# A change to a kernel

A Trainium2 kernel in raw Bass. Each change is traced through the code before it is run; then its result is given, and at the end why.

## The inputs

From the reference program:

~~~python
D_MODEL = 1024
BATCH = 1
SEQ = 1024
DEPTH = 2
DEC_BATCH = 8
DEC_SEQ = 1
PAST_LEN = 256
PAGE_SIZE = 128
HEAD_DIM = 64
A_HEADS = (D_MODEL // 2) // HEAD_DIM
A_WIDTH = A_HEADS * HEAD_DIM
IDX_HEADS = 8
IDX_DIM = 64
TOPK_MAX = 256
Q_BLOCK = 128
B_GDIM = 64
B_GROUPS = (D_MODEL // 2) // B_GDIM
B_WIDTH = B_GROUPS * B_GDIM
CHUNK = 128
C_HDIM = 64
C_HEADS = D_MODEL // C_HDIM
DECAY_LORA = 64
AAA_LORA = 64
MV_LORA = 32
N_EVEN = (DEPTH + 1) // 2
N_ODD = DEPTH // 2
N_VRES = max(N_ODD - 1, 0)
ALPHA = (2 * DEPTH) ** 0.25
BETA = (8 * DEPTH) ** -0.25
LN_EPS = 1e-5
GN_EPS = 64e-5
EVEN_SIZES = (A_WIDTH, A_WIDTH, A_WIDTH, IDX_HEADS * IDX_DIM, IDX_DIM, IDX_HEADS, A_WIDTH, B_WIDTH, B_WIDTH, B_WIDTH)
EVEN_IN = sum(EVEN_SIZES)
EVEN_SPLIT = tuple(sum(EVEN_SIZES[: i + 1]) for i in range(len(EVEN_SIZES) - 1))
kernel_name = "dsa_gmlp_rwkv7_deepnorm_hybrid_step"
F32 = jnp.float32
~~~

The reference program's inputs, by name, type and shape:

~~~text
x_prompt: float32 [1, 1024, 1024]
x_sample: float32 [8, 1, 1024]
cache_k: float32 [1, 20, 128, 8, 64]
cache_v: float32 [1, 20, 128, 8, 64]
cache_idx_k: float32 [1, 20, 128, 64]
state_wkv: float32 [1, 8, 16, 64, 64]
state_shift: float32 [1, 8, 1024]
page_table: int32 [8, 2]
ln_g: float32 [2, 1024]
ln_b: float32 [2, 1024]
e_w_in: float32 [1, 1024, 4168]
e_w_out: float32 [1, 1024, 1024]
b_ws: float32 [1, 8, 128, 128]
b_bs: float32 [1, 8, 128]
b_ln_g: float32 [1, 512]
b_ln_b: float32 [1, 512]
c_mu: float32 [1, 6, 1024]
c_w_in: float32 [1, 4, 1024, 1024]
c_w0: float32 [1, 1024]
c_w1: float32 [1, 1024, 64]
c_w2: float32 [1, 64, 1024]
c_a0: float32 [1, 1024]
c_a1: float32 [1, 1024, 64]
c_a2: float32 [1, 64, 1024]
c_v0: float32 [0, 1024]
c_v1: float32 [0, 1024, 32]
c_v2: float32 [0, 32, 1024]
c_kk: float32 [1, 1024]
c_ka: float32 [1, 1024]
c_rk: float32 [1, 16, 64]
c_lnx_g: float32 [1, 1024]
c_lnx_b: float32 [1, 1024]
c_w_out: float32 [1, 1024, 1024]
~~~

## The kernel

This version passes the check below. Parts that the changes do not touch are left out, as marked.

~~~python
from contextlib import ExitStack, contextmanager
import numpy as np
import concourse.bass as bass
from concourse import mybir
F32 = mybir.dt.float32
BF16 = mybir.dt.bfloat16
I32 = mybir.dt.int32
ALU = mybir.AluOpType
ACT = mybir.ActivationFunctionType
AX = mybir.AxisListType
P = 128
D = 1024
KD = D // P
T = 1024
# ... lines 15 to 25 left out
EVEN_IN = COL_GB + AW
# ... lines 27 to 30 left out
    def __init__(self, eng, sem, first=0):
        self.eng, self.sem, self.n = eng, sem, first
# ... lines 33 to 57 left out
    def sem(name):
        mine.append(nc.alloc_semaphore(prefix + name))
        return mine[-1]
# ... lines 61 to 72 left out
def phase_even_in(nc, g, xT):
    with ExitStack() as c:
        sb = lambda n, s, d=F32: c.enter_context(nc.sbuf_tensor(n, s, d))
        sem = phase_semaphores(nc, c, "")
# ... lines 77 to 146 left out
        def evacuate(eng, copy, done, parity):
            for n, (si, t) in enumerate(order):
# ... lines 149 to 154 left out
                copy(stage[0:rows(t), n % NB, 0:cw], ps[n % NB][0:rows(t), 0:cw]).then_inc(done, 1)
# ... lines 156 to 165 left out
        def _(act):
            evacuate(act, nc.scalar.copy, ev_a, 1)
# ... lines 168 to 182 left out
def phase_sample_scores(nc, g, xT, score_s, lrow, room):
    with ExitStack() as c:
        sb = lambda n, s, d=F32: c.enter_context(nc.sbuf_tensor(n, s, d))
        sem = phase_semaphores(nc, c, "")
# ... lines 187 to 254 left out
        def _(dve):
# ... lines 256 to 260 left out
            link(nc.vector.tensor_tensor(heads(qi_s[:]), heads(qi_s[:]), ki_s[:].unsqueeze(1).broadcast_to([DB, H, HD]), ALU.mult))
# ... lines 262 to 269 left out
            for b in range(DB):
                link(nc.vector.tensor_tensor(prod[:].rearrange("p g (h d) -> p g h d", h=H),
                                             ic[:, b].unsqueeze(2).broadcast_to([P, 2, H, HD]),
                                             heads(qib[:, b]).unsqueeze(1).broadcast_to([P, 2, H, HD]), ALU.mult))
# ... lines 274 to 276 left out
            link(nc.vector.tensor_tensor(ix[:], ix[:], wib[:].unsqueeze(2).broadcast_to([P, DB, 2, H]), ALU.mult))
            nc.vector.tensor_reduce(sc[:], ix[:], AX.X, ALU.add).then_inc(scored, 1)
            for b in range(DB):
                link(nc.vector.tensor_tensor(prod[:], kc[:, b], qb[:, b].unsqueeze(1).broadcast_to([P, 2, AW]), ALU.mult))
# ... lines 281 to 312 left out
        def _(act):
            act.dma_start(w[:], g["e_w_in"][:, COL_GA:COL_GA + AW].rearrange("(k p) n -> p k n", p=P)).then_inc(w_in, 16)
            for t in range(NT + 1):
# ... lines 316 to 322 left out
                nc.scalar.copy(stage[:, t % 4, 0:m], ps_ga[t % 3][:, 0:m]).then_inc(ga_read, 1)
# ... lines 324 to 328 left out
def phase_index(nc, g, xT, qT, kT, score, score_s):
    with ExitStack() as c:
        sb = lambda n, s, d=F32: c.enter_context(nc.sbuf_tensor(n, s, d))
        sem = phase_semaphores(nc, c, "")
# ... lines 333 to 467 left out
        def _(act):
            n = 0
            for kind, m in groups:
                act.wait_ge(pe_done, n + 1)
                if kind == "ki":
                    for h in range(2):
                        r = slice(h * HD, (h + 1) * HD)
                        ins = nc.scalar.copy(kiT[r, h, m * AW:(m + 1) * AW], ps[n % NB][r])
# ... lines 476 to 478 left out
                nc.scalar.copy(blocks(kind, m)[1], ps[n % NB][:]).then_inc(act_done, 1)
# ... lines 480 to 490 left out
            for q, (s, t) in enumerate(rest):
# ... lines 492 to 495 left out
                if is_gate[s]:
# ... lines 497 to 500 left out
                    nc.scalar.copy(stage[:, q % 4, 0:m], ps[n % NB][:, 0:m]).then_inc(act_done, 1)
                else:
                    nc.scalar.copy(stage[:, q % 4, 0:m], ps[n % NB][:, 0:m]).then_inc(act_done, 1)
# ... lines 504 to 560 left out
def phase_attend(nc, g, qT, kT, score):
    with ExitStack() as c:
        sb = lambda n, s, d=F32: c.enter_context(nc.sbuf_tensor(n, s, d))
        sem = phase_semaphores(nc, c, "")
# ... lines 565 to 579 left out
        ps_s = [c.enter_context(nc.psum_tensor(f"at_pss{i}", [P, T], F32)) for i in range(2)]
        ps_t = [c.enter_context(nc.psum_tensor(f"at_pst{i}", [P, AW], F32)) for i in range(2)]
        ps_o = [c.enter_context(nc.psum_tensor(f"at_pso{i}", [P, AW], F32)) for i in range(2)]
# ... lines 583 to 621 left out
        def _(pe):
# ... lines 623 to 635 left out
            def attend_values(u):
# ... lines 637 to 641 left out
                for n in groups_of(u):
                    _, k0, m = tg[n]
                    pe.wait_ge(ev, n + 1)
                    for j in range(m):
                        last = nc.tensor.matmul(ps_o[i % 2][:, h * HD:(h + 1) * HD], pT[:, n % 4, j * P:(j + 1) * P],
                                                v[:, k0 + j, h * HD:(h + 1) * HD], start=(k0 + j == 0), stop=(k0 + j == i))
                    last.then_inc(pv, 1)
            for u, (i, h) in enumerate(units):
# ... lines 650 to 653 left out
                for s0, w in pieces(keys_of(i)):
                    last = nc.tensor.matmul(ps_s[u % 2][:, s0:s0 + w], qT[:, h // 2, i * P:(i + 1) * P], kz[:, h, s0:s0 + w],
# ... lines 656 to 665 left out
        def _(act):
# ... lines 667 to 674 left out
            for h in range(0, H, 2):
                nc.scalar.copy(kz[0:HD, h], kT[0:HD, h // 2]).then_inc(kz_a, 1)
# ... lines 677 to 685 left out
        def _(dve):
            link = Chain(dve, link_v)
            def finish(i):
# ... lines 689 to 695 left out
                link(nc.vector.tensor_tensor(o[:, i % 2].rearrange("p (h d) -> p h d", h=H),
                                             ps_o[i % 2][:].rearrange("p (h d) -> p h d", h=H),
                                             rden[:, a:b].unsqueeze(2).broadcast_to([P, H, HD]), ALU.mult))
# ... lines 699 to 708 left out
            for u, (i, h) in enumerate(units):
# ... lines 710 to 714 left out
                nc.vector.tensor_tensor_reduce(s[:, u % 2, 0:n], ps_s[u % 2][:, 0:n], bias[:, u % 2, 0:n], 1.0, -HUGE,
# ... lines 716 to 724 left out
class SampleAttend:
    def __init__(self, nc, g, score_s, lrow, sb, sem, ident, ps, ps_back):
# ... lines 727 to 734 left out
        self.ps_p, self.ps_v, self.ps_o = ps[:, 0:2 * H * DB], ps[:, 2 * H * DB:2 * H * DB + DB * 8], ps_back
# ... lines 736 to 754 left out
    def logits(self, dve):
# ... lines 756 to 759 left out
        link(nc.vector.tensor_tensor(lrow[:], lrow[:], self.score_s[0:DB, 0:SKEYS].unsqueeze(1).broadcast_to([DB, H, SKEYS]), ALU.add))
        link(nc.vector.tensor_reduce(mx[:], lrow[:], AX.X, ALU.max))
        nc.vector.tensor_tensor(lrow[:], lrow[:], mx[:].unsqueeze(2).broadcast_to([DB, H, SKEYS]), ALU.subtract).then_inc(self.shifted, 1)
    def shares(self, dve):
# ... lines 764 to 767 left out
        nc.vector.tensor_tensor(lrow[:], lrow[:], den[:].unsqueeze(2).broadcast_to([DB, H, SKEYS]), ALU.mult).then_inc(self.probs, 1)
    def own_value(self, dve):
# ... lines 770 to 773 left out
        self.link(nc.vector.tensor_tensor(self.vp[:].rearrange("p (h d) -> p h d", h=H), self.v_s[:].rearrange("p (h d) -> p h d", h=H),
                                          self.lrow[:, :, PAST:PAST + 1].broadcast_to([DB, H, HD]), ALU.mult))
# ... lines 776 to 782 left out
    def gate(self, dve, out):
        dve.wait_ge(self.back, 1)
        self.link(self.nc.vector.tensor_tensor(out, self.ps_o[0:DB, :], self.vp[:], ALU.add))
# ... lines 786 to 803 left out
    def turn_back(self, pe):
        pe.wait_ge(self.oT_d, 1)
        for ct in range(4):
            last = self.nc.tensor.transpose(self.ps_o[0:DB, ct * P:(ct + 1) * P], self.oT[:, ct, :], self.ident[:])
# ... lines 808 to 811 left out
def phase_gate_out(nc, g, score_s, lrow, x_of):
    with ExitStack() as c:
        sb = lambda n, s, d=F32: c.enter_context(nc.sbuf_tensor(f"go_{n}", s, d))
        sem = phase_semaphores(nc, c, "go_")
# ... lines 816 to 833 left out
        ps_s = c.enter_context(nc.psum_tensor("go_pss", [P, AW], F32))
# ... lines 835 to 839 left out
        tr, srcT_d, mm, y_d, link_v, var_d, rstd_d = (sem(n) for n in ("tr", "srcT_d", "mm", "y_d", "link", "var_d", "rstd_d"))
        stored, bv_out = [sem(f"stored{i}") for i in range(2)], sem("bv_out")
        side = SampleAttend(nc, g, score_s, lrow, sb, sem, ident, ps_s, ps_x)
# ... lines 843 to 970 left out
        def _(act):
            for s in range(NT + 4):
# ... lines 973 to 980 left out
                if 1 <= s <= LAST + 1:
                    t = s - 1
                    m = rows(t)
                    for half in range(2):
# ... lines 985 to 987 left out
                        nc.scalar.copy(srcT[:, t % 2, half * 4:half * 4 + 4, 0:m],
# ... lines 989 to 995 left out
        def _(pool):
            nc.gpsimd.memset(nhalf[:], -0.5).then_inc(half_d, 1)
            pool.wait_ge(half_d, 1)
            for s in range(NT + 4):
# ... lines 1000 to 1008 left out
                if s >= 3:
                    t = s - 3
                    m, k = rows(t), t % 2
                    pool.wait_ge(var_d, t + 1)
                    nc.gpsimd.tensor_tensor(rstd[0:m, k:k + 1], veps[0:m, k:k + 1], nhalf[0:m], ALU.pow).then_inc(rstd_d, 1)
        @block.vector
        def _(dve):
# ... lines 1016 to 1029 left out
            def gate(t):
# ... lines 1031 to 1035 left out
                if t < LAST:
                    dve.wait_ge(mix, t + 1)
                    link(nc.vector.tensor_tensor(hd(o), hd(ps_x[:]), bs[:].unsqueeze(2).broadcast_to([P, H, HD]), ALU.add))
                else:
                    dve.wait_ge(vn_d, t + 1)
                    link(nc.vector.tensor_tensor(hd(o), hd(vn[0:m, k]), w00[:].unsqueeze(2).broadcast_to([DB, H, HD]), ALU.mult))
                    link(nc.vector.tensor_tensor(hd(o), hd(o), b00[:].unsqueeze(2).broadcast_to([DB, H, HD]), ALU.add))
                nc.vector.tensor_tensor(o, o, sg[0:m, k], ALU.mult).then_inc(gated, 1)
            def finish(t):
# ... lines 1045 to 1056 left out
                nc.vector.tensor_scalar(veps[0:m, k:k + 1], mv[0:m, 1:2], LN_EPS, None, ALU.add).then_inc(var_d, 1)
# ... lines 1058 to 1087 left out
def phase_out(nc, name, ident_d, src_d, w_d, residual_of, gain_d, bias_d, dests_of, beside):
    with ExitStack() as c:
        sb = lambda n, s, d=F32: c.enter_context(nc.sbuf_tensor(f"{name}_{n}", s, d))
        sem = phase_semaphores(nc, c, f"{name}_")
# ... lines 1092 to 1105 left out
        tr, srcT_d, mm, y_d, link_v, var_d, rstd_d, link_p = (sem(n) for n in ("tr", "srcT_d", "mm", "y_d", "link", "var", "rstd_d", "linkp"))
# ... lines 1107 to 1172 left out
        def _(act):
# ... lines 1174 to 1178 left out
            for n in range(2 * (NT + 1)):
# ... lines 1180 to 1186 left out
                nc.scalar.copy(srcT[:, t % 2, hf * 4:hf * 4 + 4, 0:m],
                               ps_t[n % 4][:].rearrange("p (j n) -> p j n", j=4)[:, :, 0:m]).then_inc(srcT_d, 1)
        @block.gpsimd
        def _(pool):
            nc.gpsimd.memset(nhalf[:], -0.5).then_inc(link_p, 1)
            pool.wait_ge(link_p, 1)
            for t in tiles:
                m, k = rows(t), t % 2
                side.gpsimd(pool, t)
                pool.wait_ge(var_d, t + 1)
                nc.gpsimd.tensor_tensor(rstd[0:m, k:k + 1], veps[0:m, k:k + 1], nhalf[0:m], ALU.pow).then_inc(rstd_d, 1)
        @block.vector
        def _(dve):
            link = Chain(dve, link_v)
            total = [0, 0]
            for t in tiles:
# ... lines 1203 to 1216 left out
                nc.vector.tensor_scalar(veps[0:m, k:k + 1], mv[0:m, 1:2], LN_EPS, None, ALU.add).then_inc(var_d, 1)
                dve.wait_ge(rstd_d, t + 1)
                link(nc.vector.tensor_scalar(y[0:m, k], y[0:m, k], mv[0:m, 0:1], rstd[0:m, k:k + 1], ALU.subtract, ALU.mult))
# ... lines 1220 to 1225 left out
CL = 64
PAIRS = D // P
CHUNKS = T // CL
# ... lines 1229 to 1232 left out
QP = PAIRS // 2
PC = QP * CHUNKS
# ... lines 1235 to 1239 left out
def phase_rwkv_in(nc, g, smp, pcs):
    with ExitStack() as c:
        sb = lambda n, s, d=F32: c.enter_context(nc.sbuf_tensor(f"ri_{n}", s, d))
        sem = phase_semaphores(nc, c, "ri_")
# ... lines 1244 to 1261 left out
        cs, ep, sq, nrm, kkn, tk, b_ = (one(18 + i) for i in range(7))
# ... lines 1263 to 1270 left out
        after = xT[:].rearrange("p k t -> p (k t)")
# ... lines 1272 to 1284 left out
        r_ev, k_ev, sq_d, ep_d, em_d, ex_d, nrm_d, M_ev = (sem(n) for n in ("r_ev", "k_ev", "sq_d", "ep_d", "em_d", "ex_d", "nrm_d", "M_ev"))
# ... lines 1286 to 1312 left out
        def _(sp):
# ... lines 1314 to 1345 left out
            for h in range(2):
                sp.dma_start(g["Tt"][h, BLK:CL, :, 0:BLK], none[:].unsqueeze(1).broadcast_to([BLK, PAIRS * CHUNKS, BLK])).then_inc(none_out, 16)
# ... lines 1348 to 1357 left out
            for x in range(ITEMS + 3):
# ... lines 1359 to 1377 left out
                if x >= 3:
# ... lines 1379 to 1382 left out
                    sp.dma_start(g["M"][ct * CHUNKS + c0:ct * CHUNKS + c0 + n // CL].rearrange("c q t -> q c t"),
# ... lines 1384 to 1499 left out
        def _(pe):
# ... lines 1501 to 1540 left out
            for x in range(ITEMS + 2):
# ... lines 1542 to 1555 left out
                if 0 <= y < ITEMS:
                    pe.wait_ge(sq_d, y + 1)
                    pe.wait_ge(nrm_d, y) if y else pe.wait_ge(lo_ev, 2 * (ITEMS - 1))
                    wd = PIECES[item(y)[1]][1]
                    nc.tensor.matmul(ps_n[:, 0:wd], same[:], sq[:, 0:wd], start=True, stop=True).then_inc(n_mm, 1)
                if x < ITEMS:
# ... lines 1562 to 1565 left out
                    if x >= 2:
                        pe.wait_ge(sq_d, x - 1)
# ... lines 1568 to 1606 left out
            for i in range(2 * NVG):
# ... lines 1608 to 1619 left out
                if i < 4:
                    pe.wait_ge(r_ev, ITEMS)
                    pe.wait_ge(sq_d, ITEMS)
# ... lines 1623 to 1639 left out
        def _(act):
# ... lines 1641 to 1660 left out
            for x in range(ITEMS + 2):
                ct, q = item(x)
                y, z, p = x - 1, x - 2, x % 2
                if x < ITEMS:
# ... lines 1665 to 1680 left out
                    nc.scalar.copy(r_sb[:, p, 0:wd], ps_r[p][:, 0:wd]).then_inc(r_ev, 1)
                if 0 <= y < ITEMS:
# ... lines 1683 to 1686 left out
                    nc.scalar.activation(nrm[:, 0:wd], ps_n[:, 0:wd], ACT.Sqrt).then_inc(nrm_d, 1)
                if x < ITEMS:
# ... lines 1689 to 1696 left out
                    nc.scalar.copy(k_sb[:, p, 0:wd], ps_k[p][:, 0:wd]).then_inc(k_ev, 1)
                    nc.scalar.activation(sq[:, 0:wd], ps_k[p][:, 0:wd], ACT.Square, scale=cols[:, 2, ct:ct + 1]).then_inc(sq_d, 1)
                if z >= 0:
# ... lines 1700 to 1703 left out
                    nc.scalar.copy(Mst[:, z % 2, 0:n], ps_M[:, 0:n]).then_inc(M_ev, 1)
# ... lines 1705 to 1708 left out
            nc.scalar.copy(bon[:].rearrange("p t h -> p (t h)"), ps_b[:, 0:NT * 2 * PAIRS]).then_inc(bon_d, 1)
            def turned(bt):
# ... lines 1711 to 1713 left out
                nc.scalar.copy(Dt[:], Db[:, 0].rearrange("p i k -> p k i")).then_inc(Dt_d, 1)
            def corner(bt):
                for r in range(4):
# ... lines 1717 to 1719 left out
                    for h in range(2):
                        hi = slice(h * CL + BLK, (h + 1) * CL)
                        nc.scalar.copy(P2[hi, cc], ps[4][hi, :].rearrange("p (c t) -> p c t", t=BLK)).then_inc(t_ev, 1)
                    act.wait_ge(t_mm, 2 * n + 2)
                    for h in range(2):
                        lo = slice(h * CL, h * CL + BLK)
                        nc.scalar.copy(P1[lo, cc], ps[5][lo, :].rearrange("p (c t) -> p c t", t=BLK)).then_inc(t_ev, 1)
            act.wait_ge(b_d, ITEMS)
            act.wait_ge(smp_d, 5 * PAIRS)
            for i in range(2 * NVG):
# ... lines 1730 to 1739 left out
                if j == 0:
                    if i >= 4:
                        act.wait_ge(v_out[i % 4], 16 * stores_before(i, i % 4))
                    if t < NT:
                        nc.scalar.copy(permuted(vst[:, i % 4]), natural(ps[i % 4][:])).then_inc(v_ev, 1)
                    else:
                        nc.scalar.copy(vst[:, i % 4, 0:P], ps[i % 4][:, 0:P]).then_inc(v_ev, 1)
# ... lines 1747 to 1757 left out
        def _(pool):
            def step(ins, s, value):
                ins.then_inc(s, 1)
                pool.wait_ge(s, value)
            nc.gpsimd.memset(xT[:, :, 0:1], 0.0).then_inc(zero_d, 1)
            nc.gpsimd.memset(none[:], 0.0).then_inc(zero_d, 1)
            for x in range(ITEMS + 1):
# ... lines 1765 to 1768 left out
                if x < ITEMS:
# ... lines 1770 to 1773 left out
                    step(nc.gpsimd.tensor_tensor(ex[:, p, 0:n], cs[:, 0:n], ea[:, x % 3, 0, 0:n], ALU.subtract), csx_d, x + 1)
                    pool.wait_ge(ep_d, x + 1)
                    c0 = PIECES[q][0] // CL
                    step(nc.gpsimd.tensor_copy(pcs[:, ct, c0:c0 + n // CL], ep[:, 0:n].rearrange("p (c t) -> p c t", t=CL)[:, :, CL - 1]), pc_d, x + 1)
# ... lines 1778 to 1794 left out
            for i, (a, t) in enumerate(tiles):
# ... lines 1796 to 1799 left out
                bh = bon[:, t].rearrange("q (p o) -> q o p", o=2)[:, :, a * QP:(a + 1) * QP].unsqueeze(3).broadcast_to([P, 2, QP, CL])
# ... lines 1801 to 1808 left out
        def _(dve):
            def step(ins, s, value):
                ins.then_inc(s, 1)
                dve.wait_ge(s, value)
            def shift(n, q):
# ... lines 1814 to 1825 left out
                if q == 2:
                    step(nc.vector.tensor_tensor(tS[:], dS[:], mu[:, MIX[n]].unsqueeze(2).broadcast_to([P, KD, DB]), ALU.mult), smix, 2 * n + 1)
# ... lines 1828 to 1838 left out
            step(nc.vector.tensor_tensor(dS[:], prv[:], xs[:], ALU.subtract), ready, 1)
# ... lines 1840 to 1880 left out
                    dve.wait_ge(k2_d, y + 1)
                    step(nc.vector.tensor_tensor(K[:, p, 0:n], tk[:, 0:n], em[:, p, 0:n], ALU.mult), K_d, y + 1)
                    dve.wait_ge(b_d, y + 1)
                    step(nc.vector.tensor_tensor(B[:, p, 0:n], b_[:, 0:n], em[:, p, 0:n], ALU.mult), B_d, y + 1)
                    if y >= 2:
                        dve.wait_ge(b_mm, y - 1)
                    step(nc.vector.scalar_tensor_tensor(prod[:, p, 0:n], r_sb[:, p, 0:n], rk, tk[:, 0:n], ALU.mult, ALU.mult), prod_d, y + 1)
                if x >= ITEMS - 2:
                    shift(4, x - ITEMS + 2)
                    shift(5, x - ITEMS + 2)
            def invert(bt):
                dve.wait_ge(nb_in, 64 * (bt + 1))
                if bt:
                    dve.wait_ge(D_out, 80 * bt)
                at = bt * SUB
                step(nc.vector.memset(Db[:], 0.0), sub_v, at + 1)
                step(nc.vector.memset(Db[:].rearrange("p b s t -> p b (s t)")[:, :, 0:BLK * BLK:BLK + 1], 1.0), sub_v, at + 2)
                for i, j in enumerate(range(BLK - 1, 0, -1)):
                    m = BLK - j
                    tm = tmp[:, 0:2 * j * m].rearrange("p (b s t) -> p b s t", b=2, s=j)
                    step(nc.vector.tensor_tensor(tm, Nb[:, :, 0:j, j:j + 1].broadcast_to([P, 2, j, m]),
                                                 Db[:, :, j:j + 1, j:BLK].broadcast_to([P, 2, j, m]), ALU.mult), sub_v, at + 2 * i + 3)
                    step(nc.vector.tensor_tensor(Db[:, :, 0:j, j:BLK], Db[:, :, 0:j, j:BLK], tm, ALU.add), sub_v, at + 2 * i + 4)
            invert(0)
            invert(1)
            dve.wait_ge(xm_d, mixed[(5, 2)])
            dve.wait_ge(lnx_in, 64)
            for i, (a, t) in enumerate(tiles):
                m = AW if t < NT else P
                n = i - i // (NT + 1)
                dve.wait_ge(sig_d, i + 1)
                if i >= 2 and tiles[i - 2][1] < NT:
                    dve.wait_ge(Gg_d, i - 2 - (i - 2) // (NT + 1) + 1)
                elif i >= 2:
                    dve.wait_ge(shift_out, 32 + 64)
                pv = natural(ps[(NVG + i) % 4][:]) if t < NT else ps[(NVG + i) % 4][:, 0:m]
                view = permuted if t < NT else (lambda ap: ap[:, 0:m])
                step(nc.vector.tensor_tensor(view(silu[:, i % 2]), view(sig[:, i % 2]), pv, ALU.mult), silu_d, i + 1)
                if t == NT:
                    continue
                lb = lnx[:, 1].rearrange("q (o n) -> q o n", o=2)[:, :, a * QP * CL:(a + 1) * QP * CL]
                o2 = lambda ap: ap.rearrange("q (o n) -> q o n", o=2)
                dve.wait_ge(vb_d, n + 1)
                step(nc.vector.tensor_tensor(o2(Ab[:, n % 2]), o2(Ab[:, n % 2]), lb, ALU.add), vl_d, n + 1)
                step(nc.vector.tensor_tensor(Ab[:, n % 2], Ab[:, n % 2], silu[:, i % 2], ALU.mult), Ab_d, n + 1)
GN_EPS = 64e-5
GROUPS = 2
QUADS = CHUNKS // QP
BLOCKS = GROUPS * QUADS
HOPS = BLOCKS * QP
DEEP = 3
SETS = 8
AHEAD = 6
def phase_wkv(nc, g, pcs):
    with ExitStack() as c:
        sb = lambda n, s, d=F32: c.enter_context(nc.sbuf_tensor(f"wk_{n}", s, d))
        sem = phase_semaphores(nc, c, "wk_")
        eye, mb = sb("eye", [P, CL]), sb("mb", [P, 2, CL])
        DRA = sb("DRA", [P, 3, DEEP, QP, QP, CL])
        Bt, Kt = sb("B", [P, 2, QP, QP, CL]), sb("K", [P, 2, QP, QP, CL])
        Tt = sb("T", [P, DEEP, QP, QP, CL])
        VU = sb("VU", [P, DEEP, QP, 2, QP, CL])
        KB, rr = sb("KB", [P, 2, QP, QP, 2, CL]), sb("rr", [P, 2, QP, QP, 2, CL])
# ... lines 1944 to 1950 stand in the diff
        ps_x, ps_u = (xu[:, :, i * P:(i + 1) * P].rearrange("p q (i d) -> p q i d", i=2) for i in range(2))
        os = [c.enter_context(nc.psum_tensor(f"wk_os{i}", [P, 2, QP, CL], F32)) for i in range(2)]
        ps_o, ps_s = [b[:, 0] for b in os], [b[:, 1] for b in os]
        ps_i = [c.enter_context(nc.psum_tensor(f"wk_i{i}", [P, 2, AW], F32)) for i in range(2)]
        c_in, bk_in = sem("c_in"), [sem(f"bk_in{i}") for i in range(2)]
        ra_in, t_in, v_in, g_in = ([sem(f"{n}{i}") for i in range(3)] for n in ("ra_in", "t_in", "v_in", "g_in"))
# ... lines 1957 to 1963 stand in the diff
        def place(j):
            m, r = divmod(j, SETS)
            return m, r % QP, 2 * (r // QP)
        def sets_at(cc):
            return [j for j in (AHEAD + 2 * cc, AHEAD + 2 * cc + 1) if j < SETS * BLOCKS]
        @block.sync
        def _(sp):
            def by_channel(name, m):
                gr, qd = divmod(m, QUADS)
                return g[name].rearrange("(p q) t -> q p t", q=P)[:, gr * QP:(gr + 1) * QP, qd * QP * CL:(qd + 1) * QP * CL].rearrange("q p (c t) -> q p c t", t=CL)
            def by_token(name, h, m):
                gr, qd = divmod(m, QUADS)
                k = (h * PAIRS + gr * QP) * CL
                return g[name][qd * QP * CL:(qd + 1) * QP * CL, k:k + QP * CL].rearrange("(c t) n -> t c n", t=CL)
            def load_bk(m):
                if m >= 2:
                    sp.wait_ge(i_mm, SETS * (m - 1))
                for name, buf in (("B", Bt), ("K", Kt)):
                    sp.dma_start(buf[:, m % 2], by_channel(name, m)).then_inc(bk_in[m % 2], 16)
            def load_ra(m):
                if m >= DEEP:
                    sp.wait_ge(o_mm, QP * (m - DEEP + 1))
                for i, name in ((1, "R"), (2, "A")):
                    sp.dma_start(DRA[:, i, m % DEEP], by_channel(name, m)).then_inc(ra_in[m % DEEP], 16)
            def load_tv(m):
                gr, qd = divmod(m, QUADS)
                if m >= DEEP:
                    sp.wait_ge(o_mm, QP * (m - DEEP + 1))
                for h in range(2):
                    t4 = g["Tt"][h].rearrange("s (p c) t -> s p (c t)", p=PAIRS)
                    for q in range(2):
                        p0 = gr * QP + 2 * q
                        sp.dma_start(Tt[half(h ^ q), m % DEEP, 2 * q:2 * q + 2].rearrange("s p c t -> s p (c t)"),
                                     t4[:, p0:p0 + 2, qd * QP * CL:(qd + 1) * QP * CL]).then_inc(t_in[m % DEEP], 16)
                    sp.dma_start(VU[half(1 - h), m % DEEP, :, h].rearrange("t c p d -> t c (p d)"), by_token("v", h, m)).then_inc(v_in[m % DEEP], 16)
            def load_g(m):
                if m >= 2:
                    sp.wait_ge(z_d, m - 1)
                for name, buf in (("Gg", Gg), ("Ab", Ab)):
                    for h in range(2):
                        sp.dma_start(buf[half(h), m % 2].rearrange("t c p d -> t c (p d)"), by_token(name, h, m)).then_inc(g_in[m % 2], 16)
            def store(m):
                sp.wait_ge(z_d, m + 1)
                for h in range(2):
                    sp.dma_start(by_token("gated", h, m), z[half(h), m % 2].rearrange("t c p d -> t c (p d)")).then_inc(z_out[m % 2], 16)
                if m % QUADS == QUADS - 1:
                    gr = m // QUADS
                    sp.wait_ge(fin_d, gr + 1)
                    for h in range(2):
                        sp.dma_start(g["p_wkv"].rearrange("(p h) v k -> h v p k", h=2)[h, :, gr * QP:(gr + 1) * QP], fin[half(h), gr]).then_inc(fin_out, 16)
            load_bk(0)
            load_ra(0)
            sp.dma_start(mb[:], g["c_mb"]).then_inc(c_in, 16)
            for h in range(2):
                sp.dma_start(eye[half(h)], g["c_ident"][half(h), half(h)]).then_inc(c_in, 16)
            load_tv(0)
            load_bk(1)
            load_ra(1)
            load_tv(1)
            load_g(0)
            for m in range(BLOCKS):
                if m + 2 < BLOCKS:
                    load_bk(m + 2)
                    load_ra(m + 2)
                    load_tv(m + 2)
                if m:
                    store(m - 1)
                if m + 1 < BLOCKS:
                    load_g(m + 1)
            store(BLOCKS - 1)
            sp.wait_ge(fin_out, 32 * GROUPS)
            for i in range(2):
                sp.wait_ge(z_out[i], 16 * 2 * BLOCKS // 2)
        @block.tensor
        def _(pe):
            def mm(out, lhsT, rhs, start, stop):
                return nc.tensor.matmul(out, lhsT, rhs, start=start, stop=stop, skip_group_check=True)
            def chunk_products(j):
                m, p, k0 = place(j)
                if j % SETS == 0:
                    pe.wait_ge(bk_in[m % 2], 32 * (m // 2 + 1))
                    pe.wait_ge(ra_in[m % DEEP], 32 * (m // DEEP + 1))
                    pe.wait_ge(dec_d, m + 1)
                if j >= 2:
                    pe.wait_ge(i_kb, j - 1)
                    pe.wait_ge(i_r, 3 * (j - 1))
                for e in range(2):
                    k = k0 + e
                    for h in range(2):
                        mm(ps_i[j % 2][half(h), h, e * 192:e * 192 + 2 * CL], Bt[half(h), m % 2, p, k], DRA[half(h), 0:2, m % DEEP, p, k], True, True)
                    for h in range(2):
                        last = mm(ps_i[j % 2][half(1 - h), h, e * 192:(e + 1) * 192], Kt[half(h), m % 2, p, k], DRA[half(h), :, m % DEEP, p, k], True, True)
                last.then_inc(i_mm, 1)
            def over(fn):
                for i in range(2):
                    for q in range(2):
                        for h in range(2):
                            last = fn(q, i, h, 2 * q + i)
                return last
            pe.wait_ge(c_in, 48)
            for j in range(AHEAD):
                chunk_products(j)
            for cc in range(HOPS):
                n, k = divmod(cc, QP)
                b2, b3, st = n % 2, n % DEEP, cc % 2
                fill = sets_at(cc)
                if k in (0, 2):
                    ready = SETS * n + 4 + 2 * k
                    pe.wait_ge(i_kb, ready)
                    pe.wait_ge(i_r, 3 * ready)
                if k == 0:
                    pe.wait_ge(v_in[b3], 32 * (n // DEEP + 1))
                    if n % QUADS == 0:
                        pe.wait_ge(state_zero, n // QUADS + 1)
                if cc:
# ... lines 2079 to 2085 stand in the diff
                        p = 2 * q + i
                        for h in range(2):
                            last = mm(ps_x[half(h ^ q), q, i], DRA[half(h), 2, b3, p, k], S[half(h), st, p], False, True)
                        if i == 1:
                            last.then_inc(x_mm[q], 1)
                if cc >= 2:
                    pe.wait_ge(O_d, cc - 1)
                over(lambda q, i, h, p: mm(ps_o[st][half(h), p], DRA[half(h), 1, b3, p, k], S[half(h), st, p], p == 0, False)).then_inc(rs_mm, 1)
                if fill:
                    chunk_products(fill[0])
                if k == 0:
                    pe.wait_ge(t_in[b3], 64 * (n // DEEP + 1))
                pe.wait_ge(X_d, 2 * cc + 2)
                over(lambda q, i, h, p: mm(ps_u[half(h), q, i], Tt[half(h ^ q), b3, p, k], X[half(h ^ q), q, i], False, True)).then_inc(u_mm, 1)
                if fill:
                    chunk_products(fill[1])
                pe.wait_ge(U_d, 2 * cc + 2)
                if cc:
                    pe.wait_ge(O_d, cc)
                over(lambda q, i, h, p: mm(ps_s[1 - st][half(h), p], KB[:, b2, p, k, h], VU[:, b3, k, h, p], p == 0, True)).then_inc(s_mm, 1)
                pe.wait_ge(rs_mm, cc + 1)
# ... lines 2107 to 2113 stand in the diff
        def _(act):
            def keep_kb(j):
                m, p, k0 = place(j)
                act.wait_ge(i_mm, j + 1)
                if m >= 2:
# ... lines 2119 to 2124 stand in the diff
                n, k = divmod(cc, QP)
                for q in range(2):
                    act.wait_ge(x_mm[q], cc + 1)
                    nc.scalar.copy(X[:, q], ps_x[:, q]).then_inc(X_d, 1)
# ... lines 2129 to 2157 stand in the diff
        def _(pool):
            def step(ins, s, value):
                ins.then_inc(s, 1)
                pool.wait_ge(s, value)
            def decays(m):
                gr, qd = divmod(m, QUADS)
                if m >= DEEP:
                    pool.wait_ge(i_mm, SETS * (m - DEEP + 1))
                nc.gpsimd.tensor_tensor(DRA[:, 0, m % DEEP], eye[:].unsqueeze(1).unsqueeze(1).broadcast_to([P, QP, QP, CL]),
                                        pcs[:, gr * QP:(gr + 1) * QP, qd * QP:(qd + 1) * QP].unsqueeze(3).broadcast_to([P, QP, QP, CL]), ALU.mult).then_inc(dec_d, 1)
            pool.wait_ge(c_in, 48)
            for m in range(DEEP):
# ... lines 2170 to 2176 stand in the diff
                pool.wait_ge(g_in[n % 2], 64 * (n // 2 + 1))
                step(nc.gpsimd.tensor_tensor(z[:, n % 2], z[:, n % 2], Gg[:, n % 2], ALU.mult), yg_d, n + 1)
                step(nc.gpsimd.tensor_tensor(z[:, n % 2], z[:, n % 2], Ab[:, n % 2], ALU.add), z_d, n + 1)
        @block.vector
        def _(dve):
            def step(ins, s, value):
                ins.then_inc(s, 1)
                dve.wait_ge(s, value)
            def keep_r(j):
                m, p, k0 = place(j)
                dve.wait_ge(i_kb, j + 1)
                if m >= 2:
                    dve.wait_ge(o_mm, QP * (m - 1))
                v4 = ps_i[j % 2][:, :, 0:384].rearrange("q h (k t) -> q h k t", k=2)
                nc.vector.tensor_tensor(rr[:, m % 2, p, k0:k0 + 2].rearrange("q k h t -> q h k t"), v4[:, :, :, CL:2 * CL],
                                        mb[:, 1].unsqueeze(1).unsqueeze(1).broadcast_to([P, 2, 2, CL]), ALU.mult).then_inc(i_r, 1)
                for h in range(2):
                    x = half(1 - h)
# ... lines 2195 to 2201 stand in the diff
                        dve.wait_ge(xc_d, n)
                    step(nc.vector.tensor_reduce(stat[:, 0], flat(o), AX.X, ALU.add), mean_d, 2 * n + 1)
                    step(nc.vector.tensor_scalar(stat[:, 0], stat[:, 0], 1.0 / CL, None, ALU.mult), mean_d, 2 * n + 2)
                elif i == 1:
                    dve.wait_ge(sq_d, n + 1)
                    if n:
                        dve.wait_ge(std_d, n)
                    step(nc.vector.tensor_reduce(stat[:, 1], flat(sq[:]), AX.X, ALU.add), var_d, 2 * n + 1)
                    step(nc.vector.tensor_scalar(stat[:, 1], stat[:, 1], 1.0 / CL, GN_EPS, ALU.mult, ALU.add), var_d, 2 * n + 2)
                else:
                    dve.wait_ge(std_d, n + 1)
                    step(nc.vector.reciprocal(stat[:, 2], stat[:, 2]), rstd_d, n + 1)
                    if n >= 2:
                        dve.wait_ge(z_out[n % 2], 32 * (n // 2))
                    step(nc.vector.tensor_tensor(flat(z[:, n % 2]), flat(o), per(2), ALU.mult), yn_d, n + 1)
            dve.wait_ge(c_in, 48)
            for j in range(AHEAD):
                keep_r(j)
            for cc in range(HOPS):
                n, k = divmod(cc, QP)
                fill = sets_at(cc)
                gr = n // QUADS
                if k == 0 and n % QUADS == 0:
# ... lines 2225 to 2241 stand in the diff
    late = (NT,)
    BH = DB * 16
    NPAR = 2 + 4 * DB
    def __init__(self, nc, g, smp, c, ident, ident_in, ps, load_src):
        self.nc, self.g, self.ch, self.ident, self.ident_in, self.ps, self.load_src = nc, g, smp, ident, ident_in, ps, load_src
        BH = self.BH
        sb = lambda n, s, d=F32: c.enter_context(nc.sbuf_tensor(f"ws_{n}", s, d))
        sem = phase_semaphores(nc, c, "ws_")
        self.vec = sb("vec", [BH, 5, HD])
        self.v, self.gate = sb("v", [BH, HD]), sb("gate", [BH, HD])
        self.par = sb("par", [BH, 4, HD])
        self.S, work = sb("S", [BH, HD, HD]), sb("work", [BH, 2 * HD * HD])
        self.prod, self.Sw = (work[:, i * HD * HD:(i + 1) * HD * HD].rearrange("p (v k) -> p v k", v=HD) for i in range(2))
        self.tok = work[0:DB, 0:5 * D].rearrange("p (q d) -> p q d", q=5)
        self.w, self.b, self.k2, self.t, self.sa, self.o, self.o2 = (sb(n, [BH, HD]) for n in ("w", "b", "k2", "t", "sa", "o", "o2"))
        self.bon, self.mean, self.var, self.rstd, self.nhalf = (sb(n, [BH, 1]) for n in ("bon", "mean", "var", "rstd", "nhalf"))
        self.c_in, self.s_in, self.vec_out, self.vec_in = (sem(n) for n in ("c_in", "s_in", "vec_out", "vec_in"))
        (self.tr, self.tok_d, self.link_v, self.half_d, self.w_d, self.k2_d, self.Sw_d, self.less_d, self.vk_d, self.S_d, self.var_d,
         self.rstd_d, self.z_d, self.stored) = (sem(n) for n in (
            "tr", "tok_d", "link", "half_d", "w_d", "k2_d", "Sw_d", "less_d", "vk_d", "S_d", "var_d", "rstd_d", "z_d", "stored"))
        self.over_v = lambda ap: ap.unsqueeze(1).broadcast_to([BH, HD, HD])
        self.over_k = lambda ap: ap.unsqueeze(2).broadcast_to([BH, HD, HD])
    def loads(self, sp):
        pass
    def sync(self, sp, t):
        g, heads = self.g, lambda ap: ap.rearrange("b (h d) -> (b h) d", d=HD)
        if t == 0:
            sp.dma_start(self.S[:], g["state_wkv"]).then_inc(self.s_in, 16)
            sp.wait_ge(self.tok_d, 5)
            sp.dma_start(g["vecs"].rearrange("q b d -> b q d"), self.tok).then_inc(self.vec_out, 16)
            sp.dma_start(self.v[:], heads(g["v"][T:TA])).then_inc(self.c_in, 16)
            sp.dma_start(self.gate[:], heads(g["gate_s"])).then_inc(self.c_in, 16)
            for i, n in enumerate(("c_ka", "c_rk", "c_lnx_g", "c_lnx_b")):
                for q in range(DB):
                    sp.dma_start(self.par[16 * q:16 * q + 16, i], g[n].rearrange("(h d) -> h d", d=HD)).then_inc(self.c_in, 16)
            sp.wait_ge(self.vec_out, 16)
            for i in range(5):
                sp.dma_start(self.vec[:, i], heads(g["vecs"][i])).then_inc(self.vec_in, 16)
        elif t == 4:
            sp.wait_ge(self.S_d, 1)
            sp.dma_start(g["s_wkv"], self.S[:]).then_inc(self.stored, 16)
            sp.wait_ge(self.z_d, 1)
            sp.dma_start(heads(g["gated"][T:TA]), self.o[:]).then_inc(self.stored, 16)
            sp.wait_ge(self.stored, 32)
            self.load_src(sp, NT)
    def tensor(self, pe, t):
        if t == 1:
            for i in range(5):
                if i >= 2:
                    pe.wait_ge(self.tok_d, i - 1)
                for kd in range(KD):
                    last = self.nc.tensor.transpose(self.ps[i % 2][0:DB, kd * P:(kd + 1) * P], self.ch[:, i, kd], self.ident[:])
                last.then_inc(self.tr, 1)
            pe.wait_ge(self.tok_d, 5)
    def scalar(self, act, t):
        if t == 2:
            act.wait_ge(self.vec_in, 80)
            self.nc.scalar.activation(self.w[:], self.vec[:, 2], ACT.Exp, scale=DECAY).then_inc(self.w_d, 1)
    def gpsimd(self, pool, t):
        nc = self.nc
        if t == 0:
            nc.gpsimd.memset(self.nhalf[:], -0.5).then_inc(self.half_d, 1)
        elif t == 1:
# ... lines 2305 to 2307 left out
            nc.gpsimd.tensor_tensor(self.Sw, self.S[:], self.over_v(self.w[:]), ALU.mult).then_inc(self.Sw_d, 1)
# ... lines 2309 to 2313 left out
        elif t == 4:
            pool.wait_ge(self.var_d, 1)
            nc.gpsimd.tensor_tensor(self.rstd[:], self.var[:], self.nhalf[:], ALU.pow).then_inc(self.rstd_d, 1)
    def vector(self, dve, t_):
        nc, ps, over_v, over_k = self.nc, self.ps, self.over_v, self.over_k
        vec, par, S, Sw, prod = self.vec, self.par, self.S, self.Sw, self.prod
# ... lines 2320 to 2330 left out
        elif t_ == 1:
            dve.wait_ge(self.c_in, 16 * self.NPAR)
            dve.wait_ge(self.vec_in, 80)
            link(nc.vector.tensor_scalar(t[:], a_, 1.0, None, ALU.subtract))
# ... lines 2335 to 2340 left out
            link(nc.vector.tensor_tensor(prod, S[:], over_v(kk_), ALU.mult))
            link(nc.vector.tensor_reduce(sa[:], prod, AX.X, ALU.add))
        elif t_ == 2:
            link(nc.vector.tensor_tensor(prod, over_k(sa[:]), over_v(b[:]), ALU.mult))
            dve.wait_ge(self.Sw_d, 1)
            nc.vector.tensor_tensor(S[:], Sw, prod, ALU.subtract).then_inc(self.less_d, 1)
            dve.wait_ge(self.less_d, 1)
        elif t_ == 3:
            dve.wait_ge(self.vk_d, 1)
            nc.vector.tensor_tensor(S[:], S[:], Sw, ALU.add).then_inc(self.S_d, 1)
            dve.wait_ge(self.S_d, 1)
            link(nc.vector.tensor_tensor(prod, S[:], over_v(r_), ALU.mult))
        elif t_ == 4:
# ... lines 2354 to 2359 left out
            link(nc.vector.tensor_scalar(o[:], o[:], mean[:], None, ALU.subtract))
            link(nc.vector.tensor_tensor(o2[:], o[:], o[:], ALU.mult))
            link(nc.vector.tensor_reduce(var[:], o2[:], AX.X, ALU.add))
            nc.vector.tensor_scalar(var[:], var[:], 1.0 / HD, GN_EPS, ALU.mult, ALU.add).then_inc(self.var_d, 1)
# ... lines 2364 to 2368 left out
SCRATCH = {"h": [TA, EVEN_IN], "cat": [T, AW], "x1": [TA, D], "e": [D, TA], "a": [D, TA], "R": [D, T], "A": [D, T], "B": [D, T], "K": [D, T],
           "M": [PAIRS * CHUNKS, P, CL], "Tt": [2, CL, PAIRS * CHUNKS, CL], "Dt": [PAIRS * CHUNKS * 2, BLK, BLK],
           "v": [TA, D], "Gg": [T, D], "Ab": [T, D], "gate_s": [DB, D], "gated": [TA, D], "vecs": [5, DB, D]}
def even_layer(nc, g, x_of):
    with ExitStack() as c:
        sb = lambda n, s: c.enter_context(nc.sbuf_tensor(n, s, F32))
        lrow, score_s = sb("lrow", [DB, H, SKEYS]), sb("score_s", [P, SROW])
        with ExitStack() as c2:
            score, qT, kT = (c2.enter_context(nc.sbuf_tensor(n, s, F32)) for n, s in (("score", [P, OFF[NT]]), ("qT", [P, 4, T]), ("kT", [P, 4, T])))
            with nc.sbuf_tensor("ei_xT", [P, KD, TA], F32) as xT:
# ... lines 2379 to 2383 left out
def dsa_gmlp_rwkv7_step(nc, g):
    tile = lambda a, t: a[t * P:t * P + rows(t)]
    even_layer(nc, g, lambda t: tile(g["x_prompt"], t) if t < NT else g["x_sample"])
    with ExitStack() as c:
        smp = c.enter_context(nc.sbuf_tensor("smp", [P, 5, KD, DB], F32))
        pcs = c.enter_context(nc.sbuf_tensor("pcs", [P, PAIRS, CHUNKS], F32))
        phase_rwkv_in(nc, g, smp, pcs)
        phase_wkv(nc, g, pcs)
# ... lines 2392 to 2397 left out
def kernel(**inputs):
# ... lines 2399 to 2405 left out
    flat = {'x_prompt': (T, D), 'x_sample': (DB, D), 'e_w_in': (D, EVEN_IN), 'cache_k': (-1, P, AW), 'cache_v': (-1, P, AW),
# ... lines 2407 to 2424 left out
    for name in _INS:
        a = np.ascontiguousarray(inputs[name])
        a = a.reshape(flat.get(name, a.shape))
# ... lines 2428 to 2441 left out
~~~

## The check

Each version is built for the chip and then run in the instruction-level simulator with its race detector on. The run must end, and the outputs must be finite and agree with the reference within bounds. A version can fail by a data race, a semaphore race, a deadlock, NaN or inf, wrong values, a read of memory that it has not written, or a refusal by the build. The simulator fills memory that was never written with NaN and refuses most reads of bytes that still belong to an earlier tile.

## Change 1, to the kernel above

~~~diff
--- before.py
+++ after.py
@@ -1944,7 +1944,8 @@
         ak = sb("ak", [P, 2, QP, QP, CL])
         Gg, Ab = sb("Gg", [P, 2, QP, QP, CL]), sb("Ab", [P, 2, QP, QP, CL])
         X, S = sb("X", [P, 2, 2, CL]), sb("S", [P, 2, QP, CL])
-        O, sq, z = sb("O", [P, 2, QP, QP, CL]), sb("sq", [P, QP, QP, CL]), sb("z", [P, 2, QP, QP, CL])
+        SP = sb("SP", [P, QP, CL])
+        O, sq, z = sb("O", [P, 3, QP, QP, CL]), sb("sq", [P, QP, QP, CL]), sb("z", [P, 2, QP, QP, CL])
         stat = sb("stat", [P, 3, 16])
         fin = sb("fin", [P, 2, QP, CL])
         xu = c.enter_context(nc.psum_tensor("wk_xu", [P, 2, AW], F32))
@@ -1957,7 +1958,7 @@
         dec_d, i_mm, i_kb, i_r = sem("dec_d"), sem("i_mm"), sem("i_kb"), sem("i_r")
         av_mm, x_mm, rs_mm, u_mm, s_mm, o_mm = sem("av_mm"), [sem(f"x_mm{q}") for q in range(2)], sem("rs_mm"), sem("u_mm"), sem("s_mm"), sem("o_mm")
         X_d, U_d, S_d, O_d, state_zero = sem("X_d"), sem("U_d"), sem("S_d"), sem("O_d"), sem("state_zero")
-        fin_mm, fin_d = sem("fin_mm"), sem("fin_d")
+        SP_d, fin_mm, fin_d = sem("SP_d"), sem("fin_mm"), sem("fin_d")
         mean_d, xc_d, sq_d, var_d, std_d, rstd_d, yn_d, yg_d, z_d = (sem(n) for n in ("mean_d", "xc_d", "sq_d", "var_d", "std_d", "rstd_d", "yn_d", "yg_d", "z_d"))
         z_out, fin_out = [sem(f"z_out{i}") for i in range(2)], sem("fin_out")
         block = c.enter_context(nc.Block())
@@ -2079,7 +2080,7 @@
                     pe.wait_ge(U_d, 2 * cc)
                 over(lambda q, i, h, p: mm(ps_x[half(h ^ q), q, i], ak[half(1 - h), b2, p, k], VU[half(1 - h), b3, k, h, p], i == 0, False)).then_inc(av_mm, 1)
                 if cc:
-                    pe.wait_ge(S_d, 4 * cc)
+                    pe.wait_ge(S_d, cc)
                 pe.wait_ge(av_mm, cc + 1)
                 for i in range(2):
                     for q in range(2):
@@ -2107,7 +2108,7 @@
                 over(lambda q, i, h, p: mm(ps_o[st][half(h), p], rr[:, b2, p, k, h], VU[:, b3, k, h, p], False, True)).then_inc(o_mm, 1)
                 if k == QP - 1 and n % QUADS == QUADS - 1:
                     gr = n // QUADS
-                    pe.wait_ge(S_d, 4 * (cc + 1))
+                    pe.wait_ge(S_d, cc + 1)
                     over(lambda q, i, h, p: mm(ps_s[1 - st][half(h), p], S[half(h), 1 - st, p], eye[half(h)], True, True)).then_inc(fin_mm, 1)
                     pe.wait_ge(fin_d, gr + 1)
         @block.scalar
@@ -2119,6 +2120,11 @@
                     act.wait_ge(o_mm, QP * (m - 1))
                 src = ps_i[j % 2][:, :, 0:384].rearrange("q h (k t) -> q h k t", k=2)[:, :, :, 0:CL]
                 nc.scalar.copy(KB[:, m % 2, p, k0:k0 + 2].rearrange("q k h t -> q h k t"), src).then_inc(i_kb, 1)
+            def root(n):
+                act.wait_ge(var_d, 2 * n + 2)
+                if n:
+                    act.wait_ge(yn_d, n)
+                nc.scalar.activation(stat[:, 2], stat[:, 1], ACT.Sqrt).then_inc(std_d, 1)
             for j in range(AHEAD):
                 keep_kb(j)
             for cc in range(HOPS):
@@ -2129,29 +2135,27 @@
                 act.wait_ge(u_mm, cc + 1)
                 for h in range(2):
                     nc.scalar.copy(VU[half(h), n % DEEP, k, h].rearrange("t (q i) d -> t q i d", q=2), ps_u[half(h)]).then_inc(U_d, 1)
+                if n and k == 2:
+                    act.wait_ge(xc_d, n)
+                    if n >= 2:
+                        act.wait_ge(var_d, 2 * (n - 1))
+                    nc.scalar.activation(sq[:], O[:, (n - 1) % 3], ACT.Square).then_inc(sq_d, 1)
+                if n >= 2 and k == 0:
+                    root(n - 2)
                 for j in sets_at(cc):
                     keep_kb(j)
                 act.wait_ge(o_mm, cc + 1)
-                if k == 0 and n >= 2:
-                    act.wait_ge(yn_d, n - 1)
-                nc.scalar.copy(O[:, n % 2, k], ps_o[cc % 2]).then_inc(O_d, 1)
-                if n and k == 1:
-                    act.wait_ge(xc_d, n)
-                    if n >= 2:
-                        act.wait_ge(var_d, 2 * (n - 1))
-                    nc.scalar.activation(sq[:], O[:, (n - 1) % 2], ACT.Square).then_inc(sq_d, 1)
-                if n and k == 3:
-                    act.wait_ge(var_d, 2 * n)
-                    nc.scalar.activation(stat[:, 2], stat[:, 1], ACT.Sqrt).then_inc(std_d, 1)
+                if k == 0 and n >= 3:
+                    act.wait_ge(yn_d, n - 2)
+                nc.scalar.copy(O[:, n % 3, k], ps_o[cc % 2]).then_inc(O_d, 1)
                 if k == QP - 1 and n % QUADS == QUADS - 1:
                     gr = n // QUADS
                     act.wait_ge(fin_mm, gr + 1)
                     nc.scalar.copy(fin[:, gr], ps_s[1 - cc % 2]).then_inc(fin_d, 1)
+            root(BLOCKS - 2)
             act.wait_ge(xc_d, BLOCKS)
-            act.wait_ge(var_d, 2 * (BLOCKS - 1))
-            nc.scalar.activation(sq[:], O[:, (BLOCKS - 1) % 2], ACT.Square).then_inc(sq_d, 1)
-            act.wait_ge(var_d, 2 * BLOCKS)
-            nc.scalar.activation(stat[:, 2], stat[:, 1], ACT.Sqrt).then_inc(std_d, 1)
+            nc.scalar.activation(sq[:], O[:, (BLOCKS - 1) % 3], ACT.Square).then_inc(sq_d, 1)
+            root(BLOCKS - 1)
         per = lambda i: stat[:, i].unsqueeze(2).broadcast_to([P, 16, CL])
         flat = lambda ap: ap.rearrange("q c p d -> q (c p) d")
         @block.gpsimd
@@ -2170,7 +2174,7 @@
                 decays(m)
             for n in range(BLOCKS):
                 pool.wait_ge(mean_d, 2 * n + 2)
-                step(nc.gpsimd.tensor_tensor(flat(O[:, n % 2]), flat(O[:, n % 2]), per(0), ALU.subtract), xc_d, n + 1)
+                step(nc.gpsimd.tensor_tensor(flat(O[:, n % 3]), flat(O[:, n % 3]), per(0), ALU.subtract), xc_d, n + 1)
                 if n + DEEP < BLOCKS:
                     decays(n + DEEP)
                 pool.wait_ge(yn_d, n + 1)
@@ -2195,7 +2199,7 @@
                     nc.vector.tensor_tensor(ak[x, m % 2, p, k0:k0 + 2], v4[x, h, :, 2 * CL:3 * CL],
                                             mb[x, 0].unsqueeze(1).broadcast_to([CL, 2, CL]), ALU.mult).then_inc(i_r, 1)
             def post(n, i):
-                o = O[:, n % 2]
+                o = O[:, n % 3]
                 if i == 0:
                     dve.wait_ge(O_d, QP * (n + 1))
                     if n:
@@ -2225,17 +2229,25 @@
                     if n:
                         dve.wait_ge(fin_mm, gr)
                     step(nc.vector.memset(S[:, cc % 2], 0.0), state_zero, gr + 1)
+                    nc.vector.memset(SP[:], 0.0).then_inc(SP_d, 1)
+                dve.wait_ge(SP_d, cc + 1)
                 dve.wait_ge(s_mm, cc + 1)
                 if cc:
                     dve.wait_ge(o_mm, cc)
-                ch = cc % CHUNKS
-                for p in range(QP):
-                    nc.vector.scalar_tensor_tensor(S[:, (cc + 1) % 2, p], S[:, cc % 2, p], pcs[:, gr * QP + p, ch:ch + 1], ps_s[1 - cc % 2][:, p],
-                                                   ALU.mult, ALU.add).then_inc(S_d, 1)
+                nc.vector.tensor_tensor(S[:, (cc + 1) % 2], SP[:], ps_s[1 - cc % 2], ALU.add).then_inc(S_d, 1)
+                ch = cc % CHUNKS + 1
+                if ch < CHUNKS:
+                    dve.wait_ge(S_d, cc + 1)
+                    nc.vector.tensor_tensor(SP[:], S[:, (cc + 1) % 2], pcs[:, gr * QP:(gr + 1) * QP, ch:ch + 1].broadcast_to([P, QP, CL]), ALU.mult).then_inc(SP_d, 1)
                 for j in fill:
                     keep_r(j)
-                if n and k in (0, 2, 3):
-                    post(n - 1, {0: 0, 2: 1, 3: 2}[k])
+                if n and k == 0:
+                    post(n - 1, 0)
+                if n >= 2 and k == 1:
+                    post(n - 2, 2)
+                if n and k == 3:
+                    post(n - 1, 1)
+            post(BLOCKS - 2, 2)
             for i in range(3):
                 post(BLOCKS - 1, i)
 class SampleStep:
~~~

### Trace

1. The diff, in order.
- Allocation: new `SP` [P, QP, CL]; `O` goes from 2 to 3 slots.
- Semaphores: `SP_d` is added.
- PE: the `S_d` waits go from `4 * cc` and `4 * (cc + 1)` to `cc` and `cc + 1`.
- ACT: `root(n)` is added; the Square moves to k == 2 and now sits before the keeps; the Sqrt moves to k == 0 of block n for block n-2; the guard on `O` becomes `yn_d >= n - 2`; the tail changes.
- Pool: the subtract uses `O[:, n % 3]`.
- DVE: `post` uses `n % 3`; the state update becomes one add and one multiply through `SP`; the post stages move to k = 0, 1 and 3, with a new tail.

2. Constants: QP=4, CHUNKS=16, QUADS=4, BLOCKS=8, HOPS=32. Does SBUF still fit? Growth is 1024 B + 4096 B. The printed tiles of this phase, with `smp` and `pcs`, total about 181,000 B, well under 208 KiB. PSUM is unchanged: xu 2, os 2, ps_i 4, which makes 8 banks. Space closes.

3. Does the split update compute the same state? The old code was S[cc+1] = S[cc]*pcs[cc%16] + ps_s. The new code at hop cc adds `SP` to ps_s, then forms SP = S[(cc+1)%2] * pcs[ch] with ch = cc%16+1, which is the factor that hop cc+1 needs. Hop 0 uses the zero memset, equal to 0*pcs[0]. Hop 14 forms ch=15 for hop 15. Hop 15 has ch=16, so it is skipped. Hop 16 memsets `SP` again. The values agree, with an index of at most 15.

4. Do the `SP_d` counts meet `dve.wait_ge(SP_d, cc + 1)`? The memset at hop 0 gives 1 and the wait is 1. The multiplies at hops 0 to 14 bring it to 16, and hop 15 waits for 16. At hop 16 the memset gives 17 and the wait is 17. Hops 16 to 30 bring it to 32, and hop 31 waits for 32. `S_d` is one per hop, so it reaches cc+1 after hop cc. PE at hop cc needs S[cc%2], written at hop cc-1, when `S_d` is cc. The final product waits for 16 and 32, which are the adds of hops 15 and 31. The counts are exact.

5. DVE queue hazards: the Trainium skill's VectorE page says a same-engine read after write is not made safe by the DRAIN.
- The add writes S, then `dve.wait_ge(S_d, cc + 1)` stands before the multiply that reads it.
- The multiply writes SP, and the wait on `SP_d` stands before the next add.
- That same `S_d` wait also covers the multiply overwriting the SP the add has just read.
- At hop 15 there is no such wait, so can the hop 16 memset of SP overtake the add's read? Before it stands `dve.wait_ge(fin_mm, gr)` with gr=1, and `fin_mm` follows PE's `pe.wait_ge(S_d, cc + 1)` with 16. The add is complete.
- The multiply of hop cc reads S[(cc+1)%2], which is rewritten at hop cc+2, after `SP_d >= cc + 2` was met at hop cc+1.

6. Operand rules: the add takes one PSUM input, `ps_s` [P,4,64] fp32, and one SBUF input. The multiply takes two SBUF inputs, both from partition 0, and pcs [P,4,1] broadcasts to [P,4,64]. Both are legal on VectorE.

7. PSUM banks: os[i] holds both ps_o[i] and ps_s[i]. DVE at hop cc reads os[1-st]. Except at the group ends, PE next writes that bank in the `rs_mm` products of hop cc+1, after `S_d >= cc + 1`, which now covers the single add whole. The o_mm products meanwhile write os[st], the other bank. ACT reads os[1-st] for its hop cc+1 copy only after `o_mm`, itself behind that wait. ACT's read of os[1-st] from hop cc-1 is fenced by PE's `pe.wait_ge(O_d, cc)` before s_mm. At group ends, ACT's `fin` copy follows `fin_mm`. No two engines meet in a bank.

8. Is slot `O[:, n % 3]` free? At block 3, k=0, ACT waits `yn_d >= 1`, so post(0,2) has finished its multiply from O[0]. The Square of block 0 precedes it through sq_d, var_d and std_d. Block 7 waits for 5, which is block 4's multiply, and 7%3 = 4%3 = 1. Blocks 0 to 2 use fresh slots. All four readers or writers (ACT copy, Pool subtract, Square, post) use modulo 3, so reuse is ordered.

9. The `stat` and `sq` buffers.
- Square of n-1 overwrites sq after `var_d >= 2(n-1)`, when the reduce of n-2 is finished.
- post(n-1,1) writes stat1 after `std_d >= n-1`, when root(n-2) has read it.
- root(n) writes stat2 after `yn_d >= n`, when block n-1's multiply has read it; it reads stat1 after `var_d` of 2n+2.
- post(n,0) writes stat0 after `xc_d >= n`.
- The tail Square dropped its own var_d wait, but `root(BLOCKS - 2)` just before it waits for `var_d` of 14, the same value.

10. Do the shifted stages wait on each other forever? For block n:
- ACT hop 4n, root(n-2): needs post(n-2,1) from DVE hop 4n-1, which needs the Square from ACT hop 4n-2, and yn_d n-2 from DVE hop 4n-3.
- DVE hop 4n, post(n-1,0): needs O_d 4n from ACT hop 4n-1.
- DVE hop 4n+1, post(n-2,2): needs root(n-2), issued at ACT hop 4n.
- Pool then finishes z of n-2 and subtracts for n-1.
- ACT hop 4n+2, Square(n-1): needs xc_d n, available after DVE hop 4n+1. PE's hop 4n+1 s_mm needs O_d 4n+1, ACT's hop 4n copy.
- DVE hop 4n+3, post(n-1,1): needs that Square.
Each edge points back to an earlier hop, or to an earlier place in the same one.

11. Do later z results starve SP? z of block m-1 now arrives near block m+1, k=1, and `store(m-1)` blocks SP until then. The next loads are for block m+3, and B/K are first needed at hop 4(m+3)-3, block m+2, k=1. Numbers: store(0) passes near hop 9, and block 4's B/K are wanted at hop 13. load_g(2) waits for z_d 1; its use is at hop 17. `decays(4)` runs in Pool iteration 1, after hop 9, and is wanted at hop 13; its `i_mm` wait of 16 is met by hop 4. z slot reuse: post(2,2) at hop 17 waits for z_out[0] of 32, from store(0). No cycle.

12. Tail: roots 0-5 run in the loop, then 6 and 7; Squares 0-6, then 7; post stage 2 for 0-5, then 6 and 7. post(6,2) needs std_d 7 from root(6), which needs var_d 14 (hop 31) and yn_d 6 (hop 29). Pool then subtracts block 7 after mean_d 16, the Square gives sq_d 8, var_d reaches 16, and root(7) has yn_d 7. z_out[1] >= 96 needs the stores of 1, 3 and 5, all due. Every count reaches 8 or 16.

13. Nothing found leads to a failure. The riskiest new access is the second memset of `SP` at hop 16 against the add of hop 15, closed by `dve.wait_ge(fin_mm, gr)` through PE's wait on `S_d`. After it comes the reuse of `O`, closed by `act.wait_ge(yn_d, n - 2)`. The forecast is that the version passes.

Verdict before the run: it passes the check (chance of passing: 94 in 100).

### Result

The version passed the check.

## Why change 1 passed

A near version deadlocked:

~~~text
DeadlockException: Deadlock detected!
simulate(): machine quiescent with 42 timeline(s) still parked — deadlock:
  core 0 I-12834: parked on SemWait { wait: SyncWait { sync_type: semaphore, id: 142, ant_name: Some("wk_z_d"), wait_mode: sem_ge_imm, wait_value: Some(1), wait_reg: None }, receive_overhead_ns: 0 }
  core 0 I-13754: parked on SemWait { wait: SyncWait { sync_type: semaphore, id: 126, ant_name: Some("wk_X_d"), wait_mode: sem_ge_imm, wait_value: Some(20), wait_reg: None }, receive_overhead_ns: 29 }
[cut]
~~~

From that version to this one (the hunks that bear on the fault; 4 others are left out):

~~~diff
--- before.py
+++ after.py
@@ -1946,5 +1946,5 @@
         X, S = sb("X", [P, 2, 2, CL]), sb("S", [P, 2, QP, CL])
         SP = sb("SP", [P, QP, CL])
-        O, sq, z = sb("O", [P, 2, QP, QP, CL]), sb("sq", [P, QP, QP, CL]), sb("z", [P, 2, QP, QP, CL])
+        O, sq, z = sb("O", [P, 3, QP, QP, CL]), sb("sq", [P, QP, QP, CL]), sb("z", [P, 2, QP, QP, CL])
         stat = sb("stat", [P, 3, 16])
         fin = sb("fin", [P, 2, QP, CL])
@@ -2146,7 +2146,7 @@
                     keep_kb(j)
                 act.wait_ge(o_mm, cc + 1)
-                if k == 0 and n >= 2:
-                    act.wait_ge(yn_d, n - 1)
-                nc.scalar.copy(O[:, n % 2, k], ps_o[cc % 2]).then_inc(O_d, 1)
+                if k == 0 and n >= 3:
+                    act.wait_ge(yn_d, n - 2)
+                nc.scalar.copy(O[:, n % 3, k], ps_o[cc % 2]).then_inc(O_d, 1)
                 if k == QP - 1 and n % QUADS == QUADS - 1:
                     gr = n // QUADS
~~~

The easiest place to break was the reuse of an `O` slot. `post(n - 2, 2)`, the only source of `yn_d`, now runs at k == 1 of block n.

The near version kept two slots, so at hop 8 (n = 2, k = 0) ACT stood at `act.wait_ge(yn_d, n - 1)`, value 1, ahead of its `O` copy. The increment to 1 comes from `post(0, 2)` on DVE at hop 9. DVE there first needs `s_mm` of 10 from PE's hop 9. PE stops earlier in that hop, at `pe.wait_ge(X_d, 2 * cc + 2)`, which is 20, while ACT has brought `X_d` only to 18. That matches I-13754. I-12834, parked on `wk_z_d` for 1, is likely `store(0)`, which SP reaches before `load_g(2)`, a victim: block 0 has no z without `yn_d`. ACT's own parked wait is in the cut part, so the link through it comes from the code.

With three slots, slot 0 is first reused at hop 12, and `act.wait_ge(yn_d, n - 2)` asks there for 1, given at hop 9. In general hop 4n needs what DVE does at hop 4n-3, so the edge points back. The deciding rule comes from the code: a wait on an in-order queue may not need work that lies behind that queue's own later copies.

The trace in hindsight. The forecast was right. Steps 8 and 10 decided it. Step 8 showed slot reuse guarded at block 3 by `yn_d >= 1`, and step 10 put `yn_d` of n-2 at DVE hop 4n-3, ahead of ACT hop 4n. Step 10 traced that edge for `root(n-2)` and did not name the guard before the `O` copy, which needs the same value; there the near version locked. Step 13 ranked the `SP` memset above this risk. The pass settles the doubts about cycles through SP, Pool and the tail in the simulator; a chip run is not run.

To carry over. When a post-processing stage is moved to a later hop, recount each buffer-reuse wait that depends on it: the signal may not need, directly or through other engines, work that lies behind that wait on its own queue, and if it does, another slot for the buffer or an earlier hop for the stage can cure it.
